# A change to a kernel

A Trainium2 kernel in Tile. Each change is traced through the code before it is run; then its result is given, and at the end why.

## The inputs

From the reference program:

~~~python
D_MODEL = 1024
BATCH = 1
SEQ = 256
DEPTH = 2
HEAD_DIM = 64
N_Q_A = 16
N_KV_A = 2
GROUP_A = N_Q_A // N_KV_A
WINDOW = 128
BLOCK = 128
N_H_B = 16
ROT_DIM = HEAD_DIM // 4
ROPE_THETA = 500000.0
D_FF = -(-8 * D_MODEL // (3 * 256)) * 256
N_MIXERS = 2
N_A = (DEPTH + 1) // 2
N_B = DEPTH // 2
QKV_A = (N_Q_A + 2 * N_KV_A) * HEAD_DIM
QKV_B = 3 * N_H_B * HEAD_DIM
EPS = 1e-6
DEPTH_2 = 1
D_MIX = D_MODEL
D_A = D_MIX // 2
D_B = D_MIX - D_A
N_HEADS_A = 8
HEAD_DIM_A = D_A // N_HEADS_A
N_GROUPS_B = 8
GROUP_DIM_B = D_B // N_GROUPS_B
CHUNK = 128
CONV_WIDTH = 31
D_IN = 2 * D_A + 2 * D_B
D_FF_2 = -(-8 * D_MODEL // (3 * 256)) * 256
N_MOD = 6
_drawn_inputs = setup_inputs
def setup_inputs(seed=0):
    out = dict(first_inputs(seed))
    for name, value in second_inputs(seed + 1).items():
        if name != "x":
            out[name + "_2"] = value
    return out
def setup_inputs(seed=0):
    import zlib
    import numpy as np
    out = dict(_drawn_inputs(seed))
    spreads = {}
    factors = {'ada_b': 3.793,
     'norm1_g': 4.121,
     'q_norm_a': 8.0,
     'k_norm_a': 8.0,
     'sinks_a': 6.178,
     'b_in_2': 6.057,
     'a_ln_g_2': 18.811,
     'a_ln_b_2': 43.473,
     'b_conv_b_2': 4.953,
     'b_gn_g_2': 7.866,
     'b_gn_b_2': 40.211,
     'out_norm_a_g_2': 3.547,
     'out_norm_b_g_2': 2.994,
     'a_spatial_b_2': 4.201,
     'norm2_g_2': 4.137,
     'ada_f_b_2': 2.717}
    for name, (base, spread) in spreads.items():
        noise = np.random.default_rng([zlib.crc32(name.encode()), seed]).standard_normal(out[name].shape)
        drawn = base * np.exp(spread * noise) if base else spread * noise
        out[name] = __import__('jax').numpy.asarray(drawn.astype(out[name].dtype))
    for name, factor in factors.items():
        out[name] = (out[name] * factor).astype(out[name].dtype)
    return out
~~~

## The kernel

This version passes the check below. Parts that the changes do not touch are left out, as marked.

~~~python
from contextlib import ExitStack
import numpy as np
import concourse.bass as bass
import concourse.tile as tile
from concourse import mybir
from concourse._compat import with_exitstack
F32 = mybir.dt.float32
F32R = mybir.dt.float32r
I32 = mybir.dt.int32
AF = mybir.ActivationFunctionType
ALU = mybir.AluOpType
PSUM = bass.MemoryType.PSUM
AX = mybir.AxisListType
P = 128
S = 256
D = 1024
KT = D // P
# ... lines 18 to 23 left out
LNEXP = "natural_log_exp_and_others"
SILU = "silu_and_others"
GELU = "gelu_and_others"
W = ("w", "wo", "wq")
SIGM = "sigmoid_and_others"
C_ID, C_ROPE, C_COL = 0, 128, 256
# ... lines 30 to 44 left out
def block_kernel(ctx: ExitStack, tc: tile.TileContext, T: dict, out: bass.AP):
# ... lines 46 to 48 left out
    const = ctx.enter_context(tc.tile_pool(name="const", bufs=1))
    raw_p = ctx.enter_context(tc.tile_pool(name="raw", bufs=NRAW))
    hl_p = ctx.enter_context(tc.tile_pool(name="hl", bufs=NHL))
    acc_p = ctx.enter_context(tc.tile_pool(name="accs", bufs=2))
    res = ctx.enter_context(tc.tile_pool(name="res", bufs=1))
    tmp = ctx.enter_context(tc.tile_pool(name="tmp", bufs=2))
    ps_p = ctx.enter_context(tc.tile_pool(name="ps", bufs=1, space=PSUM))
    cyc = {"tags": [0, 1, 2, 3], "used": [0, 0, 0, 0], "i": 0}
    held, adds, turns = [], [], []
# ... lines 58 to 66 left out
    def ps(name, tag=None, hold=False):
        if tag is None:
            tag = min((i for i in cyc["tags"] if i not in held), key=lambda i: cyc["used"][i])
        if any(e[0] == tag for e in adds):
            flush_adds()
        cyc["i"] += 1
        cyc["used"][tag] = cyc["i"]
        cyc["tag"] = tag
        if hold:
            held.append(tag)
        return ps_p.tile([P, 512], F32, tag=f"ps{tag}", name=name)
    def accs(name):
        return [ps_p.tile([P, 2, 256], F32, tag=f"acc{b}", name=f"{name}{b}") for b in range(4)]
    items = []
    state = {"dma": 0, "prep": 0, "half": 0}
    ready = []
    def issue_dma():
# ... lines 84 to 88 left out
        t = raw_p.tile([P, 2048], F32, tag="raw", name=f"raw{j}")
        v = t[:, :it["a"] * it["b"]].rearrange("p (a b) -> p a b", a=it["a"])
        if it["kind"] == "wo":
            for h, s in enumerate(it["src"]):
                sp.dma_start(v[64 * h:64 * h + 64], s)
        elif it["kind"] == "adaS":
            for g in range(2):
                sp.dma_start(t.rearrange("p (k g f) -> p k g f", k=8, g=2)[:, :, g], it["src"][:, :, g])
        else:
            sp.dma_start(v, it["src"])
        it["t"] = t
    def half(name):
        return (hl_p.tile([P, 1024], F32R, tag="hi", name="hi" + name),
                hl_p.tile([P, 1024], F32R, tag="lo", name="lo" + name))
    def split_w(hi, lo, src, later=None):
        act.activation(hi, src, AF.Copy)
        low = lambda: dve.tensor_tensor(lo, src, hi.bitcast(F32), op=ALU.subtract)
        low() if later is None else later.append(low)
    def prep_one(later=None, kinds=("adaS", "ada") + W):
        j = state["prep"]
        while j < state["dma"] and (items[j].get("done") or items[j]["kind"] not in kinds):
# ... lines 110 to 116 left out
        if kind == "wq":
            hi, lo = half(f"q{j}")
            for a in range(2):
                src = t[:, a * 512:(a + 1) * 512].rearrange("p (t d) -> p t d", d=64)
                oh, ol = (x.rearrange("p (t a d) -> p t a d", a=2, d=64)[:, :, a, :] for x in (hi, lo))
                split_w(oh, ol, src, later)
            hi2, lo2 = half(f"k{j}")
            split_w(hi2[:, :256], lo2[:, :256], t[:, D:1280], later)
            ready.append((hi, lo))
            ready.append((hi2, lo2))
        elif kind in W:
            h = state["half"]
            hi, lo = half(f"{j}_{h}")
            split_w(hi, lo, t[:, h * 1024:(h + 1) * 1024], later)
            ready.append(tuple(x.rearrange("p (a b) -> p a b", a=it["a"] // 2) for x in (hi, lo)))
# ... lines 132 to 138 left out
    def finish(it, later=None):
        it["done"] = True
        while state["prep"] < len(items) and items[state["prep"]].get("done"):
            state["prep"] += 1
            issue_dma() if later is None else later.append(issue_dma)
    def prep(n=3):
        n = min(n, NHL - len(ready))
        while n > 0:
            k = prep_one()
            if k is None:
                return
            n -= k in W
    def get():
        tick()
        while len(ready) < 2:
            if prep_one() is None:
                assert prep_one(kinds=("adap",)) is not None
        return ready.pop(0), ready.pop(0)
# ... lines 157 to 161 left out
    def wk(w, k, per, cols):
        hi, lo = w[k // per]
        return hi[:, k % per, cols], lo[:, k % per, cols]
    fillers = []
    def fill(n):
        for _ in range(min(n, len(fillers))):
            fillers.pop(0)()
# ... lines 169 to 171 left out
    invf, eps, halfpi, eps64 = (cst[:, C_COL + i:C_COL + i + 1] for i in range(4))
# ... lines 173 to 181 left out
    colC = const.tile([P, P], F32, name="colC")
# ... lines 183 to 187 left out
    C0, C1, C2, C3, C4, C5, C6, C7 = 0, 16, 32, 36, 40, 44, 48, 52
    cond = const.tile([P, 16], F32, name="cond")
    bias_of = {"f0": colC[:, C0:C0 + 8], "f1": colC[:, C0 + 8:C0 + 16]}
# ... lines 191 to 194 left out
    groups, mods, open_groups, gtag = {}, {}, [], {}
    ones32 = const.tile([P, 32], F32, name="ones32")
    sel2 = const.tile([P, 2], F32, name="sel2")
    def mod(key):
        while key not in mods:
            if adds or turns:
                tick()
            elif fillers:
                fill(1)
            elif prep_one() is None:
                assert prep_one(kinds=("adap",)) is not None
        return mods[key]
    def columns(key, rows4):
        m = const.tile([P, 8], F32, name=f"mod_{key}")
        row = tmp.tile([P, 256], F32, tag="h32", name="adarow", bufs=4)
        act.activation(row, rows4[:, :256], AF.Copy)
        def turn():
            r = ps(f"cols_{key}")
            for h in range(2):
                pe.transpose(r[:, h * P:(h + 1) * P], row[:, h * P:(h + 1) * P], ident)
            def add():
                dve.tensor_tensor(m.rearrange("p (q h) -> p h q", h=2),
                                  r[:, :256].rearrange("p (h x) -> p h x", h=2)[:, :, 0:P:32],
                                  bias_of[key].rearrange("p (q h) -> p h q", h=2), op=ALU.add)
                mods[key] = m
            adds.append((cyc["tag"], add))
        turns.append([2, turn])
    def ada_item(key, src, col0, j, c0, kind):
        on_pe = kind == "adap"
        def run(t):
            if j == 0:
                if key in ("02", "03"):
                    groups[key] = ps_p.tile([P, 512], F32, tag="acc0", name=f"accp_{key}")
                elif on_pe:
                    groups[key] = ps(f"accp_{key}", hold=True)
                else:
                    while len(open_groups) > 1:
                        fill(1)
                    open_groups.append(key)
                    groups[key] = acc_p.tile([P, 1024], F32, tag="acc", name=f"acc_{key}")
            g = groups[key]
            for k in range(2):
                i = c0 + 2 * j + k
                tk = t[:, k * 1024:(k + 1) * 1024]
                if on_pe:
                    for q in range(4):
                        pe.matmul(g[32 * q:32 * q + 32, :256], cond[:, i:i + 1].to_broadcast([P, 32]), tk[:, q * 256:(q + 1) * 256],
                                  start=(j == 0 and k == 0), stop=(j == 3 and k == 1), skip_group_check=True)
                elif j == 0 and k == 0:
                    dve.tensor_scalar(g, tk, cond[:, i:i + 1], None, op0=ALU.mult)
                else:
# ... lines 246 to 251 stand in the diff
                def reduce():
                    r = ps(f"red_{key}")
                    for q in range(4):
                        pe.matmul(r[32 * q:32 * q + 32, :256], ones32, g[:, q * 256:(q + 1) * 256], skip_group_check=True)
                    open_groups.remove(key)
                    columns(key, r)
                fillers.append(reduce)
            if j == 0 and on_pe and key not in ("02", "03"):
                gtag[key] = cyc["tag"]
        return dict(kind=kind, a=2, b=1024, run=run,
                    src=src[j * 256:(j + 1) * 256, col0:col0 + 1024].rearrange("(k p) n -> p k n", p=P))
    ada_w, wqkv = T["ada_w"], T["wqkv_a"][0]
    hh = [None] * KT
    def new_h(kt):
        hi = res.tile([P, 256], F32R, tag=f"hh{kt}", name=f"hh{kt}")
        lo = res.tile([P, 256], F32R, tag=f"hl{kt}", name=f"hl{kt}")
        return hi, lo
    opair = {}
    def new_o(t):
        if t % 2 == 0:
            for n in "hl":
                opair[n] = res.tile([P, 2, 256], F32R, tag=f"o{n}{t // 2}", name=f"o{n}{t // 2}")
        return opair["h"][:, t % 2], opair["l"][:, t % 2]
    def h_stage1(kt, A, r):
        t = tmp.tile([P, 256], F32, tag="h32", name="h32", bufs=4)
        dve.scalar_tensor_tensor(t, xk(kt), A, r, op0=ALU.mult, op1=ALU.mult)
        return t
    def h_stage2(kt, t, B):
        hi, lo = new_h(kt)
        act.activation(hi, t, AF.Identity, bias=B)
        dve.scalar_tensor_tensor(lo, t, B, hi.bitcast(F32), op0=ALU.add, op1=ALU.subtract)
        hh[kt] = (hi, lo)
    start_r = {}
    def adaS_run(kt):
        def run(t):
# ... lines 287 to 294 left out
            act.activation(row, pr[:, :P], AF.Copy)
            def finish():
                pm = ps(f"adaSp{kt}")
                pe.matmul(pm[:, 0:2], row, sel2)
                m = tmp.tile([P, 3], F32, tag="adaSm", name=f"adaSm{kt}")
                dve.tensor_tensor(m[:, 0:2], pm[:, 0:2], colA[:, A2 + kt:A2 + kt + 9:8], op=ALU.add)
                dve.scalar_tensor_tensor(m[:, 2:3], m[:, 1:2], 1.0, colA[:, A3 + kt:A3 + kt + 1],
                                         op0=ALU.add, op1=ALU.mult)
# ... lines 303 to 306 left out
    def adaS_item(kt):
        return dict(kind="adaS", a=8, b=256, run=adaS_run(kt),
                    src=ada_w[0].rearrange("(k p) (g f) -> p k g f", p=P, f=D)[:, :, 0:2, kt * P:(kt + 1) * P])
    def wq_item(kt):
        return dict(kind="wq", a=1, b=1280, src=wqkv[kt * P:(kt + 1) * P, :].rearrange("p (a b) -> p a b", a=1))
    items += [adaS_item(0), wq_item(0), adaS_item(1)]
    for kt in range(1, KT):
        items.append(wq_item(kt))
        if kt + 1 < KT:
            items.append(adaS_item(kt + 1))
    def kp(w, c0, kind="w"):
        return dict(kind=kind, a=8, b=256, src=w[:, c0:c0 + 256].rearrange("(k p) n -> p k n", p=P))
    def rp(w, r):
        return dict(kind="w", a=2, b=1024, src=w[r * 256:(r + 1) * 256, :].rearrange("(k p) n -> p k n", p=P))
    seq = []
    wo = T["wo_a"][0]
    for j in range(4):
        seq.append(dict(kind="wo", a=2, b=1024,
                        src=[wo[o + j * P:o + (j + 1) * P, :].rearrange("(k p) n -> p k n", p=64) for o in (0, 512)]))
# ... lines 326 to 334 left out
    n_b1 = len(seq)
    for j in range(4):
        for part in range(3):
            seq.append(kp(T["wqkv_b"][0], part * D + j * 256, "w" if j + part else "wr"))
    for j in range(4):
        seq.append(rp(T["wo_b"][0], j))
    n_ffn1 = len(seq)
    ffn_seq(T["w_gate"][1], 0, T["w_up"][1], 0, T["w_down"][1])
# ... lines 343 to 349 stand in the diff
    ffn_seq(wfi, 0, wfi, FF, T["w_ffn_out_2"][0])
    n_end = len(seq)
    plan = []
    def place(keys, at, kind="ada"):
        for i, pos in enumerate(at):
            key = keys[i // 4]
            if key[0] == "f":
                src, g, c0 = T["ada_f_w_2"], int(key[1]), 8
            elif key[0] == "2":
                src, g, c0 = T["ada_w_2"][0], int(key[1]), 8
            else:
                src, g, c0 = ada_w[int(key[0])], int(key[1]), 0
            plan.append((pos, ada_item(key, src, g * D, i % 4, c0, kind)))
    def spread(keys, lo, hi, kind="ada"):
        n = 4 * len(keys)
        place(keys, [lo + (hi - lo) * (i + 0.5) / n for i in range(n)], kind)
# ... lines 366 to 372 stand in the diff
    pi = 0
    for n, s in enumerate(seq):
        while pi < len(plan) and plan[pi][0] <= n:
            items.append(plan[pi][1])
            pi += 1
        items.append(s)
# ... lines 379 to 383 left out
    def resid_bank(b, acc, g):
        for i in range(2):
            n = 2 * b + i
            dve.scalar_tensor_tensor(xT[b][:, i], acc[b][:, i], g[:, n:n + 1], xT[b][:, i],
                                     op0=ALU.mult, op1=ALU.add)
# ... lines 389 to 394 left out
        if b == 2:
            s2 = tmp.tile([P, 2, 256], F32, tag="sqs", name="sqs", bufs=1)
            dve.tensor_tensor(s2, nst[0], nst[1], op=ALU.add)
            nst["s"] = s2
        elif b == 3:
            dve.tensor_tensor(nst["s"], nst["s"], nst[2], op=ALU.add)
            nst["l"] = sq
        nst[b] = sq
    def rstd_of(pm, shape, tag):
        r = tmp.tile(shape, F32, tag=tag, name=tag)
        act.activation(r, pm, AF.Ln, bias=eps)
        act.activation(r, r, AF.Exp, scale=-0.5)
        return r
    def on_pe(n=1):
        tick()
        for _ in range(n):
            prep_one(kinds=("adap",))
    def mean_sq(f1=1, f2=2):
        pm = ps("msq")
        fill(f1)
        for i, (t, j) in enumerate(((nst["s"], 0), (nst["s"], 1), (nst["l"], 0), (nst["l"], 1))):
            pe.matmul(pm[:, :256], ones1k, t[:, j], start=(i == 0), stop=(i == 3))
        r = rstd_of(pm[:, :256], [P, 256], "rstd")
        fill(f2)
        return r
    def norm_h(r, A, B):
        ts_ = {}
        for kt in range(KT + 1):
            if kt < KT:
                ts_[kt] = h_stage1(kt, A[:, kt:kt + 1], r)
            if kt > 0:
                h_stage2(kt - 1, ts_[kt - 1], B[:, kt - 1:kt])
    def scale_cols(name, sc, gain):
# ... lines 428 to 436 stand in the diff
    def chunk_nat(o, w):
        for tb in range(2):
            t = slice(tb * P, tb * P + P)
            for k in range(KT):
                mm3(o[:, tb * 256:(tb + 1) * 256], hh[k][0][:, t], hh[k][1][:, t], wk(w, k, 4, slice(0, 256)),
                    k == 0, k == KT - 1)
    def chunk_down(acc, w, hs, first, last, tail):
        if not last:
            for k in range(2):
# ... lines 446 to 451 stand in the diff
                    for k in range(2):
                        mm3(acc[b][:, n % 2], *wk(w, k, 1, slice(n * P, (n + 1) * P)), hs[k], False, k == 1)
                tail(b)
    def advance(acc, hs, order, gkey, skey, ckey, name, gain, first=False):
        act.preload_act_table_set(LNEXP)
        g, B = mod(gkey), mod(skey)
        A = scale_cols(name, mod(ckey), gain)
        prep(2)
        w = get()
# ... lines 461 to 464 left out
        def scaled(b):
            for i in range(2):
                act.activation(ax[b][:, i, :256], xT[b][:, i], AF.Copy, scale=A[:, 2 * b + i:2 * b + i + 1])
        for b in order[:3]:
            new_ax(b)
        for j, b in enumerate(order):
            for n in (2 * b, 2 * b + 1):
                for k in range(2):
                    mm3(acc[b][:, n % 2], *wk(w, k, 1, slice(n * P, (n + 1) * P)), hs[k], first, k == 1)
            if j == 3:
                new_ax(b)
            for i in range(2):
                n = 2 * b + i
                dve.scalar_tensor_tensor(xT[b][:, i], acc[b][:, i], g[:, n:n + 1], xT[b][:, i],
                                         op0=ALU.mult, op1=ALU.add)
# ... lines 480 to 487 left out
            if j == 2:
                s2 = tmp.tile([P, 2, 256], F32, tag="sqs", name="sqs", bufs=1)
                dve.tensor_tensor(s2, sq[0], sq[1], op=ALU.add)
            elif j == 3:
                dve.tensor_tensor(s2, s2, sq[2], op=ALU.add)
        prep(2)
        it = next(x for x in items[state["prep"]:] if x["kind"] == "wr")
        wc = it["t"].rearrange("p (k n) -> p k n", k=KT)
        pp = [ps_p.tile([P, 512], F32, tag=f"acc{order[n]}", name=f"pa{n}") for n in range(2)]
        for b in order:
            for i in range(2):
                for n in range(2):
                    pe.matmul(pp[n][:, :258], wc[:, 2 * b + i, n * P:(n + 1) * P], ax[b][:, i],
                              start=b == order[0] and i == 0, stop=b == order[3] and i == 1, skip_group_check=True)
            if b == order[0]:
                fill(2)
                pm = ps("msq")
                for i, t in enumerate((s2[:, 0], s2[:, 1], sq[3][:, 0], sq[3][:, 1])):
                    pe.matmul(pm[:, :256], ones1k, t, start=(i == 0), stop=(i == 3))
                r = rstd_of(pm[:, :256], [P, 256], "rstd")
        finish(it)
        norm_h(r, A, B)
        fill(2)
        return pp, r
    def evac(p, r):
        t = tmp.tile([P, 256], F32, tag="h32", name="pr", bufs=4)
        dve.tensor_tensor(t, p[:, :256], r, op=ALU.mult)
# ... lines 515 to 517 left out
    def ffn(start, hooks={}):
        pend = None
        for i in range(NCH):
# ... lines 521 to 523 left out
            if i == 0:
                pp, r = start
                act.preload_act_table_set(SILU)
                for n in range(2):
                    t, c = evac(pp[n], r)
                    act.activation(sg[:, n * 256:(n + 1) * 256], t, AF.Silu, bias=c)
            else:
                w = get()
                pg = ps("pg")
                chunk_mm(pg, w, False)
                act.activation(sg, pg, AF.Silu)
            prep()
            w = get()
            pu = ps("pu")
            chunk_mm(pu, w, i == 0)
            m = res.tile([P, 2, 256], F32, tag=f"ol{2 + i % 2}", name="m")
            m2 = m.rearrange("p a b -> p (a b)")
            for n in range(2):
                s = slice(n * 256, n * 256 + 256)
                dve.tensor_tensor(m2[:, s], sg[:, s], pu[:, s], op=ALU.mult)
# ... lines 544 to 546 left out
            prep()
            if i == 1:
                acc = accs("ff")
            if pend is not None:
                chunk_down(acc, get(), pend, i == 1, False, None)
                prep()
            pend = [(mh[:, k], ml[:, k]) for k in range(2)]
        return acc, pend
    with tc.manual_schedule():
        xn0 = [acc_p.tile([P, 1024], F32, tag="acc", name=f"xn{j}") for j in range(2)]
        act.dma_start(stA[A0:A0 + 8, :], rows(T["c"][0]))
        act.dma_start(stA[A1:A1 + 8, :], rows(T["c_2"][0]))
        act.preload_act_table_set(SILU)
# ... lines 560 to 580 left out
        for c, n in ((C2, "b_conv_b_2"), (C3, "b_gn_g_2"), (C4, "b_gn_b_2"), (C5, "out_norm_a_g_2"), (C6, "out_norm_b_g_2")):
# ... lines 582 to 600 left out
        ssq = tmp.tile([P, 2], F32, tag="lv", name="ssq", bufs=1)
        junk = hl_p.tile([P, 1024], F32R, tag="hi", name="junk").bitcast(F32)
        px = accs("px")
        act.activation(junk, xn0[0], AF.Square, accum_out=ssq[:, 0:1])
        act.activation(cond, colA[:, 0:16], AF.Silu)
# ... lines 606 to 609 left out
        dve.tensor_scalar(ang, posf, invf, None, op0=ALU.mult)
        dve.tensor_scalar(posf, ang, 1.0 / TWO_PI, MAGIC, op0=ALU.mult, op1=ALU.add)
        dve.tensor_scalar(posf, posf, -MAGIC, None, op0=ALU.add)
# ... lines 613 to 615 left out
        for cc in (c1, c2, c3):
            dve.scalar_tensor_tensor(ang, posf, -cc, ang, op0=ALU.mult, op1=ALU.add)
# ... lines 618 to 622 left out
        act.activation(cosT, ang, AF.Sin, scale=-1.0, bias=halfpi)
        act.preload_act_table_set(LNEXP)
        for j in range(2):
            for kt in range(KT):
# ... lines 627 to 633 left out
        act.activation(ssq, ssq, AF.Ln, scale=1.0 / D, bias=eps)
        act.activation(ssq, ssq, AF.Exp, scale=-0.5)
        prep_one()
        pm = ps("rrow")
        for j in range(2):
            dg = tmp.tile([P, P], F32, tag="h32", name="rdiag", bufs=4)
            dve.tensor_scalar(dg, ident, ssq[:, j:j + 1], None, op0=ALU.mult)
            pe.matmul(pm[:, j * P:(j + 1) * P], ones1k, dg)
        start_r["r"] = tmp.tile([P, 256], F32, tag="rstd", name="rstd0")
        act.activation(start_r["r"], pm[:, :256], AF.Copy, scale=float(D))
# ... lines 644 to 651 left out
        cyc["tags"] = [0, 1, 2]
        for kt in range(KT):
            w = get()
            for n in range(2):
                mm3(kv[:, n * 256:(n + 1) * 256], *(x[:, n * P:(n + 1) * P] for x in w[1]), hh[kt],
                    kt == 0 and n == 0, kt == KT - 1)
            if kt + 1 < KT:
                start_r[kt + 1]()
                prep_one()
            for t in range(8):
                mm3(qacc[t // 2][:, t % 2], *(x[:, t * P:(t + 1) * P] for x in w[0]), hh[kt],
                    kt == 0 and t % 2 == 0, kt == KT - 1)
            if kt + 2 < KT:
                prep_one()
            if kt == 3:
                pt = ps("stCt")
                pe.transpose(pt[:, :54], stC[:54, :], ident[:54, :54])
                dve.tensor_copy(colC[:, :54], pt[:, :54])
            if kt == 5:
# ... lines 671 to 679 left out
                pool.tensor_scalar(cosG, cosT, colC[:, C7:C7 + 1], 0.0, op0=ALU.mult, op1=ALU.add)
                Pg = tmp.tile([P, P], F32, tag="rp2", name="Pg", bufs=1)
                pool.tensor_scalar(Pg, ropeP, colC[:, C7:C7 + 1], 0.0, op0=ALU.mult, op1=ALU.add)
# ... lines 683 to 688 left out
                pool.tensor_scalar(nsnk, snk2, -1.0, 0.0, op0=ALU.mult, op1=ALU.add)
# ... lines 690 to 696 left out
        qR = [tmp.tile([P, 2, 256], F32, tag=f"qR{b}", name=f"qR{b}", bufs=1) for b in range(4)]
        fac = tmp.tile([P, 8, 4], F32, tag="fac", name="fac", bufs=1)
        nfac = tmp.tile([P, 8, 4], F32, tag="nfac", name="nfac", bufs=1)
        def rope1(b):
            src = qacc[b].rearrange("p a b -> p (a b)")
# ... lines 702 to 706 left out
        def rope2(b, qs, sq):
            def bank(i):
                return ps_p.tile([P, 512], F32, tag=f"acc{i}", name="rope")
# ... lines 710 to 729 left out
        pm, pr = ps("kms"), ps("krot")
# ... lines 731 to 761 left out
        def stage_max(t, scs):
# ... lines 763 to 765 left out
            for a in range(2):
                sm = tmp.tile([P, 3 * P], F32, tag=("az", "spl")[a], name=f"sm{a}", bufs=3)
                for qb, s in QB:
                    c = 2 * qb + a
                    dve.tensor_tensor_reduce(sm[:, s], scs[a][:, s], mask[:, s], 1.0, NEG,
                                             op0=ALU.add, op1=ALU.max, accum_out=m4[:, c:c + 1])
                sms.append(sm)
            stat[t] = (m4, sms)
        def stage_bias(t):
            m4, sms = stat[t]
            nb = tmp.tile([P, 4], F32, tag="nb", name="nb")
            dve.tensor_tensor(nb, m4, nfac[:, t], op=ALU.mult)
            dve.tensor_tensor(nb, nb, nsnk[:, 4 * t:4 * t + 4], op=ALU.min)
            es = tmp.tile([P, 4], F32, tag="es", name="es")
            dve.tensor_tensor(es, nb, snk2[:, 4 * t:4 * t + 4], op=ALU.add)
            stat[t] = (nb, es, sms)
        def stage_exp(t):
            nb, es, sms = stat[t]
            l4 = tmp.tile([P, 4], F32, tag="l4", name="l4")
            act.activation(es, es, AF.Exp)
            for a in range(2):
                for qb, s in QB:
                    c = 2 * qb + a
                    act.activation(sms[a][:, s], sms[a][:, s], AF.Exp, scale=fac[:, t, c:c + 1], bias=nb[:, c:c + 1],
                                   accum_out=l4[:, c:c + 1])
            stat[t] = (l4, es, sms)
        def stage_scale(t):
            l4, es, sms = stat[t]
            l = tmp.tile([P, 4], F32, tag="lsum", name="lsum")
            dve.tensor_tensor(l, l4, es, op=ALU.add)
            rl = tmp.tile([P, 4], F32, tag="rl", name="rl")
            dve.reciprocal(rl, l)
            for a in range(2):
                for qb, s in QB:
                    c = 2 * qb + a
                    if SC[a]:
                        dve.tensor_scalar(sms[a][:, s], sms[a][:, s], rl[:, c:c + 1], None, op0=ALU.mult)
                    else:
                        act.activation(sms[a][:, s], sms[a][:, s], AF.Copy, scale=rl[:, c:c + 1])
        def stage_tr(t):
            _, _, sms = stat.pop(t)
            pts = []
            for a in range(2):
# ... lines 809 to 812 left out
                act.activation(ptb, pp[:, :3 * P], AF.Copy)
                pts.append(ptb)
            ptr_[t] = pts
        def stage_pv(t):
# ... lines 817 to 822 left out
            hi, lo = new_o(t)
            act.activation(hi, po[:, :256], AF.Copy)
            dve.tensor_tensor(lo, po[:, :256], hi.bitcast(F32), op=ALU.subtract)
            oA[t] = (hi, lo)
        yacc, wo_q = [], []
        def wo_chunk(j):
            box = {}
            def piece(k, n0):
                def f():
                    if not yacc:
                        yacc.extend(accs("ya"))
                    if not box:
                        box["w"] = get()
# ... lines 836 to 843 left out
        on_pe(2)
        scs = stage_scores(0)
        later = []
        order = ("a", "a", "w", "", "w", "", "w", "w", "", "")
        for t in range(10):
# ... lines 849 to 858 left out
            if t < 3:
                on_pe()
# ... lines 861 to 878 left out
            for what in order[t]:
                if what == "a":
                    on_pe()
# ... lines 882 to 895 left out
        act.activation(identr, ident, AF.Copy)
# ... lines 897 to 902 left out
        act.activation(smask, gen, AF.Copy)
# ... lines 904 to 908 left out
        act.activation(tri, gen[:, 0:2 * P], AF.Copy)
        ntri, nones = tri[:, 0:P], tri[:, P:2 * P]
        oB = [None] * 8
        def group_steps(g, qg, kg, vg, zalloc):
            st = {}
            def s1(h):
                def f():
                    zt = st["z", h] = zalloc(h)
                    sl = slice((h % 2) * 64, (h % 2) * 64 + 64)
                    q, k = qg[:, h // 2], kg[:, h // 2]
                    pe.matmul(zt[:, 0:256], k[sl, 0:P], q[sl, :], start=True, stop=False, skip_group_check=True)
                    pe.matmul(zt[:, 256:384], k[sl, P:256], q[sl, P:256], start=False, stop=False, skip_group_check=True)
                    pe.matmul(zt[:, 0:384], identr, smask, start=False, stop=False, skip_group_check=True)
                    az = tmp.tile([P, 384], F32, tag="az", name="az", bufs=3)
                    act.activation(az, zt[:, :384], AF.Abs)
                    act.activation(az, az, AF.Exp, scale=-1.0)
                    act.activation(az, az, AF.Ln, bias=1.0)
                    dve.scalar_tensor_tensor(az, zt[:, :384], 0.0, az, op0=ALU.max, op1=ALU.add)
                    sh = tmp.tile([P, 384], F32R, tag="spl", name="sph", bufs=3)
                    sl_ = tmp.tile([P, 384], F32R, tag="spll", name="spll", bufs=2)
                    split_w(sh, sl_, az)
                    st["sp", h] = (sh, sl_)
                return f
            def s2(h):
                def f():
                    zt = st["z", h]
                    for i, s in enumerate(st["sp", h]):
                        pe.matmul(zt[:, :384], ntri, s, start=False, stop=False, skip_group_check=True)
                        pe.matmul(zt[:, P:256], nones, s[:, 256:384], start=False, stop=(i == 1), skip_group_check=True)
                    am = tmp.tile([P, 384], F32, tag="am", name="am", bufs=3)
                    act.activation(am, zt[:, :384], AF.Exp)
                    st["am", h] = am
                return f
            def s3(h):
                def f():
                    if h % 2 == 0:
                        st["po"] = ps("pob")
                    po, am = st["po"], st["am", h]
                    sl = slice((h % 2) * 64, (h % 2) * 64 + 64)
                    cs = slice(h * 64, h * 64 + 64)
                    pe.matmul(po[sl, :256], vg[:, 0, cs], am[:, 0:256], start=True, stop=False, skip_group_check=True)
                    pe.matmul(po[sl, P:256], vg[:, 1, cs], am[:, 256:384], start=False, stop=True, skip_group_check=True)
                    if h % 2 == 1:
                        t = 2 * g + h // 2
                        hi, lo = new_o(t)
                        act.activation(hi, po[:, :256], AF.Copy)
# ... lines 955 to 961 stand in the diff
        def run_steps(n):
# ... lines 963 to 968 stand in the diff
                    t, c = evac(start[0][n], start[1])
                    act.activation(qg[:, n], t, AF.Identity, bias=c)
                    act.activation(qg[:, n], qg[:, n], AF.Copy, scale=0.125)
            else:
                w = get()
# ... lines 974 to 992 stand in the diff
            vg = tmp.tile([P, 2, 256], F32, tag="vg", name="vg")
            act.activation(vg.rearrange("p a b -> p (a b)"), pvv, AF.Copy)
# ... lines 995 to 1009 stand in the diff
            pool.memset(ypad[i][:, 0:30], 0.0)
        wsT = res.tile([P, 8, P], F32, tag="wsT", name="wsT")
        bsT = tmp.tile([P, 4, P], F32, tag="vg", name="bsT")
        brow = [tmp.tile([P, 512], F32, tag="kg" if i < 2 else "vg", name=f"brow{i}") for i in range(3)]
        wsn = []
        def spatial_load():
            wsn[:] = [tmp.tile([P, 4, P], F32, tag=f"qR{i}", name=f"wsn{i}", bufs=1) for i in range(2)]
# ... lines 1017 to 1020 left out
            pool.dma_start(brow[0], T["b_in_2"][0, 512:1024].partition_broadcast(P))
            pool.dma_start(brow[1], T["a_ln_g_2"][0].partition_broadcast(P))
            pool.dma_start(brow[2], T["a_ln_b_2"][0].partition_broadcast(P))
        def spatial_turn():
            for h2 in range(2):
# ... lines 1026 to 1028 left out
                act.activation(wsT[:, 4 * h2:4 * h2 + 4].rearrange("p a b -> p (a b)"), pw, AF.Copy)
# ... lines 1030 to 1033 left out
        act.preload_act_table_set(SIGM)
        conv_q = []
        yc = [tmp.tile([P, 2, 256], F32, tag=f"yc{i}", name=f"yc{i}", bufs=1) for i in range(2)]
        def ycv(i):
            return yc[i // 2][:, i % 2]
        def taps(n):
            for _ in range(min(n, len(conv_q))):
                i, j = conv_q.pop(0)
                w = colD[:, 4 * j + i:4 * j + i + 1]
                src = ypad[i][:, j:j + S]
                if j == 0:
                    dve.tensor_scalar(ycv(i), src, w, colC[:, C2 + i:C2 + i + 1], op0=ALU.mult, op1=ALU.add)
                else:
                    dve.scalar_tensor_tensor(ycv(i), src, w, ycv(i), op0=ALU.mult, op1=ALU.add)
        def conv_pe(i):
            pc = ps("pc")
            for j in range(31):
# ... lines 1051 to 1061 stand in the diff
        for j in range(2):
            if j == 0:
                vals = []
                for n in range(2):
                    t, c = evac(start[0][n], start[1])
                    dve.tensor_tensor(c, c, binc(8 + n), op=ALU.add)
                    vals.append((t, c))
            else:
                w = get()
                pval = ps("pval")
# ... lines 1072 to 1078 stand in the diff
            sgt = tmp.tile([P, 512], F32, tag="sg", name="sgt")
            for n in range(2):
                i = 2 * j + n
# ... lines 1082 to 1113 stand in the diff
            pe.matmul(pm, bd64, y2)
            dve.tensor_tensor(y2, y2, pm, op=ALU.subtract)
            sq = tmp.tile([P, 512], F32, tag="qg", name="gsq")
            act.activation(sq, y2, AF.Square)
            return sq
        def gn2(j, sq):
            y2 = yc[j].rearrange("p a b -> p (a b)")
            pm2 = ps("gvar")
# ... lines 1122 to 1185 stand in the diff
        chunk_down(acc, get(), [oB[4], oB[5]], False, False, None)
        prep()
        start = advance(acc, [oB[6], oB[7]], (0, 1, 2, 3), "22", "23", "24", "A2_2", colB[:, B3:B3 + 8])
        acc, pend = ffn(start)
        act.preload_act_table_set(LNEXP)
        g = mod("25")
        chunk_down(acc, get(), pend, False, True, lambda b: resid_bank(b, acc, g))
        r = mean_sq()
        A = scale_cols("A_f", mod("f1"), colB[:, B4:B4 + 8])
        Bf = mod("f0")
        ob = [acc_p.tile([P, 1024], F32, tag="acc", name=f"ob{j}") for j in range(2)]
        for b in range(4):
            po = ps("pout")
            for i in range(2):
                kt = 2 * b + i
                t = h_stage1(kt, A[:, kt:kt + 1], r)
                act.activation(t, t, AF.Identity, bias=Bf[:, kt:kt + 1])
                for j in range(2):
                    pe.transpose(po[:, j * 256 + i * P:j * 256 + (i + 1) * P], t[:, j * P:(j + 1) * P], ident)
            for j in range(2):
# ... lines 1206 to 1208 left out
                else:
                    act.activation(o, po[:, 256:512], AF.Copy)
# ... lines 1211 to 1219 left out
def kernel(**inputs):
# ... lines 1221 to 1224 left out
    for name in _INS:
        a = np.ascontiguousarray(inputs[name])
        arrays[f"in_{name}_dram"] = a
        T[name] = nc.dram_tensor(f"in_{name}_dram", a.shape, mybir.dt.from_np(a.dtype), kind="ExternalInput").ap()
    c = constants()
    arrays["const_dram"] = c
    T["const"] = nc.dram_tensor("const_dram", c.shape, F32, kind="ExternalInput").ap()
# ... lines 1232 to 1236 left out
~~~

## The check

Each version is built for the chip and then run in the instruction-level simulator with its race detector on. The run must end, and the outputs must be finite and agree with the reference within bounds. A version can fail by a data race, a semaphore race, a deadlock, NaN or inf, wrong values, a read of memory that it has not written, or a refusal by the build. The simulator fills memory that was never written with NaN and refuses most reads of bytes that still belong to an earlier tile. Tile gives a tile its slot at its first write; tiles of one tag take their slots in the order in which the code first writes them, while other ready work may be reordered; a deadlock over slots is found when the kernel is built.

## Change 1, to the kernel above

~~~diff
--- before.py
+++ after.py
@@ -246,6 +246,7 @@
                     dve.scalar_tensor_tensor(g, tk, cond[:, i:i + 1], g, op0=ALU.mult, op1=ALU.add)
             if j == 3 and on_pe:
                 if key not in ("02", "03"):
+                    cyc["used"][gtag[key]] = cyc["i"]
                     held.remove(gtag.pop(key))
                 columns(key, g)
             elif j == 3:
@@ -343,7 +344,7 @@
     n_b2 = len(seq)
     for c0 in (1024, 1536, 1280, 1792, 512, 768, 0, 256):
         seq.append(kp(T["w_in_2"][0], c0, "wr" if c0 == 1024 else "w"))
-    for j in range(4):
+    for j in (2, 3, 0, 1):
         seq.append(rp(T["w_out_2"][0], j))
     n_ffn2 = len(seq)
     wfi = T["w_ffn_in_2"][0]
@@ -366,7 +367,7 @@
     place(["02", "03"], [0] * 8, "adap")
     place(["04"], (1, 2, 2, 3))
     spread(["05", "10", "11", "12", "13"], n_ffn0 + 2, n_b1 - 5)
-    spread(["14", "15", "20", "21"], n_b1 + 1, n_ffn1 - 3, "adap")
+    place(["14", "15", "20", "21"], [n_b1 + i for i in (3, 3, 4, 5, 6, 6, 7, 8, 9, 9, 10, 11, 12, 12, 13, 14)], "adap")
     spread(["22", "23", "24", "25"], n_ffn1 + 3, n_b2 - 4)
     spread(["f0", "f1"], n_ffn2 + 3, n_end - 6)
     plan.sort(key=lambda e: e[0])
@@ -428,9 +429,9 @@
         a = const.tile([P, KT], F32, name=name)
         dve.scalar_tensor_tensor(a, sc, 1.0, gain, op0=ALU.add, op1=ALU.mult)
         return a
-    def chunk_mm(o, w, kouter):
+    def chunk_mm(o, w, kouter, ns=(0, 1)):
         order = ([(k, n) for k in range(KT) for n in range(2)] if kouter else
-                 [(k, n) for n in range(2) for k in range(KT)])
+                 [(k, n) for n in ns for k in range(KT)])
         for k, n in order:
             mm3(o[:, n * 256:(n + 1) * 256], *wk(w, k, 4, slice(n * P, (n + 1) * P)), hh[k],
                 k == 0 and (n == 0 or not kouter), k == KT - 1)
@@ -446,6 +447,8 @@
                 for n in range(8):
                     mm3(acc[n // 2][:, n % 2], *wk(w, k, 1, slice(n * P, (n + 1) * P)), hs[k],
                         first and k == 0 and n % 2 == 0, False)
+                if tail and k == 0:
+                    tail(k)
         else:
             for b in range(4):
                 for n in (2 * b, 2 * b + 1):
@@ -955,7 +958,7 @@
                         dve.tensor_tensor(lo, po[:, :256], hi.bitcast(F32), op=ALU.subtract)
                         oB[t] = (hi, lo)
                 return f
-            return [s1(0), s1(1), s2(0), s1(2), s2(1), s3(0), s1(3), s2(2), s3(1), s2(3), s3(2), s3(3)]
+            return [s1(0), s1(1), s2(0), s2(1), s1(2), s1(3), s3(0), s3(1), s2(2), s2(3), s3(2), s3(3)]
         def zacc(h):
             return ps_p.tile([P, 512], F32, tag=f"acc{h}", name="zacc")
         steps = []
@@ -963,6 +966,7 @@
             for _ in range(min(n, len(steps))):
                 steps.pop(0)()
         for g in range(4):
+            run_steps(2)
             qg = tmp.tile([P, 2, 256], F32, tag="qg", name="qg")
             if g == 0:
                 for n in range(2):
@@ -974,19 +978,19 @@
                 pq = ps("pq")
                 chunk_mm(pq, w, False)
                 act.activation(qg.rearrange("p a b -> p (a b)"), pq, AF.Copy, scale=0.125)
-            run_steps(2)
             prep()
-            on_pe()
-            run_steps(2)
+            run_steps(4)
+            if g > 0:
+                on_pe()
             w = get()
             pk = ps("pk")
             chunk_mm(pk, w, g == 0)
             kg = tmp.tile([P, 2, 256], F32, tag="kg", name="kg")
             act.activation(kg.rearrange("p a b -> p (a b)"), pk, AF.Copy)
-            run_steps(2)
             prep()
-            on_pe()
-            run_steps(2)
+            run_steps(4)
+            if g > 0:
+                on_pe()
             w = get()
             pvv = ps("pvv")
             chunk_nat(pvv, w)
@@ -995,15 +999,14 @@
             run_steps(2)
             prep()
             on_pe(2)
-            run_steps(99)
             steps = group_steps(g, qg, kg, vg, (lambda h: ps("zps")) if g == 3 else zacc)
         acc = accs("yb")
+        run_steps(2)
         for j in range(3):
-            run_steps(2)
-            chunk_down(acc, get(), [oB[2 * j], oB[2 * j + 1]], j == 0, False, None)
-            run_steps(2)
+            chunk_down(acc, get(), [oB[2 * j], oB[2 * j + 1]], j == 0, False, (lambda k: run_steps(2)) if j == 2 else None)
+            run_steps(4 if j < 2 else 0)
             prep()
-        run_steps(99)
+            on_pe()
         start = advance(acc, [oB[6], oB[7]], (0, 1, 2, 3), "12", "13", "14", "A2_1", colA[:, A5 + 8:A5 + 16])
         ypad = [tmp.tile([P, 30 + S], F32, tag=("az", "az", "az", "spl")[i], name=f"yp{i}", bufs=3) for i in range(4)]
         for i in range(4):
@@ -1051,11 +1054,17 @@
                 dt, nb = (("rp0", 1), ("adaS", 2), ("rp1", 1), ("adaS", 2), ("rp2", 1))[j % 5]
                 dg = tmp.tile([P, P], F32, tag=dt, name="dg", bufs=nb)
                 w = colD[:, 4 * j + i:4 * j + i + 1]
-                if j % 2 == 0:
+                if j % 3 == 2:
                     act.activation(dg, ident, AF.Copy, scale=w)
                 else:
                     pool.tensor_scalar(dg, ident, w, 0.0, op0=ALU.mult, op1=ALU.add)
                 pe.matmul(pc[:, :256], dg, ypad[i][:, j:j + S], start=(j == 0), stop=(j == 30))
+                if j in (10, 20):
+                    prep(1)
+                if j % 2 == 1:
+                    taps(1)
+            return pc
+        def conv_out(i, pc):
             act.activation(ycv(i), pc[:, :256], AF.Identity, bias=colC[:, C2 + i:C2 + i + 1])
         def binc(c):
             return colC[:, C1 + c:C1 + c + 1]
@@ -1072,7 +1081,7 @@
                 chunk_mm(pval, w, False)
                 vals = [(pval[:, n * 256:(n + 1) * 256], binc(10 + n)) for n in range(2)]
             prep()
-            taps(8)
+            taps(4)
             w = get()
             pgt = ps("pgt")
             chunk_mm(pgt, w, j == 0)
@@ -1082,32 +1091,43 @@
                 s = slice(n * 256, n * 256 + 256)
                 act.activation(sgt[:, s], pgt[:, s], AF.Sigmoid, bias=binc(12 + i))
                 dve.scalar_tensor_tensor(ypad[i][:, 30:], *vals[n], sgt[:, s], op0=ALU.add, op1=ALU.mult)
-            prep()
             if j == 0:
                 conv_q = [(i, jj) for jj in range(31) for i in (0, 1)]
-            taps(8)
-        act.preload_act_table_set(GELU)
+            else:
+                act.preload_act_table_set(GELU)
+            prep()
+            taps(4)
         v2 = [acc_p.tile([P, 512], F32, tag="acc", name=f"v2{i}") for i in range(2)]
+        pcs = {}
         for j in range(2):
             w = get()
             pvv = ps("pv2")
             chunk_nat(pvv, w)
+            prep(2)
+            for tb in range(2):
+                dve.tensor_tensor(v2[tb][:, j * 256:(j + 1) * 256], pvv[:, tb * 256:(tb + 1) * 256],
+                                  brow[0][:, j * 256:(j + 1) * 256], op=ALU.add)
             for tb in range(2):
                 vv = v2[tb][:, j * 256:(j + 1) * 256]
-                dve.tensor_tensor(vv, pvv[:, tb * 256:(tb + 1) * 256], brow[0][:, j * 256:(j + 1) * 256], op=ALU.add)
                 act.activation(vv, vv, AF.Gelu)
-            prep()
-            taps(8)
-        conv_pe(2)
-        uT = [tmp.tile([P, 2, 256], F32, tag=f"qR{j}", name=f"uT{j}", bufs=1) for j in range(2)]
-        st6 = tmp.tile([P, 2, 6], F32, tag="st6", name="st6", bufs=1)
-        mv = tmp.tile([P, 2, 2], F32, tag="mv", name="mv", bufs=1)
+            if j == 1:
+                act.preload_act_table_set(LNEXP)
+                st6 = tmp.tile([P, 2, 6], F32, tag="st6", name="st6", bufs=1)
+                mv = tmp.tile([P, 2, 2], F32, tag="mv", name="mv", bufs=1)
+                for tb in range(2):
+                    dve.bn_stats(st6[:, tb], v2[tb])
+                    dve.bn_aggr(mv[:, tb], st6[:, tb])
+                lv = tmp.tile([P, 2], F32, tag="lv", name="lv", bufs=1)
+                act.activation(lv, mv[:, :, 1], AF.Ln, bias=eps)
+                act.activation(lv, lv, AF.Exp, scale=-0.5)
+            taps(6)
+            pcs[2 + j] = conv_pe(2 + j)
+            conv_out(2 + j, pcs[2 + j])
+        taps(99)
         for tb in range(2):
-            dve.bn_stats(st6[:, tb], v2[tb])
-            dve.bn_aggr(mv[:, tb], st6[:, tb])
-        taps(8)
-        conv_pe(3)
-        taps(99)
+            dve.tensor_scalar(v2[tb], v2[tb], mv[:, tb, 0:1], lv[:, tb:tb + 1], op0=ALU.subtract, op1=ALU.mult)
+            dve.tensor_tensor(v2[tb], v2[tb], brow[1], op=ALU.mult)
+            dve.tensor_tensor(v2[tb], v2[tb], brow[2], op=ALU.add)
         def gn1(j):
             pm = ps("gmean")
             y2 = yc[j].rearrange("p a b -> p (a b)")
@@ -1122,64 +1142,68 @@
             pe.matmul(pm2, bd64, sq)
             r = rstd_of(pm2, [P, 512], "sg")
             dve.tensor_tensor(y2, y2, r, op=ALU.mult)
-        def half_norm(src, gcols, t0):
+        def norm_sum(src):
             pm = ps("hms")
             for j in range(2):
                 sq = tmp.tile([P, 2, 256], F32, tag="sq", name="sqh")
                 act.activation(sq, src[j], AF.Square)
                 for n in range(2):
                     pe.matmul(pm[:, :256], ones512, sq[:, n], start=(j == 0 and n == 0), stop=(j == 1 and n == 1))
+            return pm
+        def norm_apply(src, pm, gcols, t0):
             r = rstd_of(pm[:, :256], [P, 256], "rstd")
             for i in range(4):
                 h = tmp.tile([P, 256], F32, tag="h32", name="h32", bufs=4)
                 dve.scalar_tensor_tensor(h, src[i // 2][:, i % 2], colC[:, gcols + i:gcols + i + 1], r,
                                          op0=ALU.mult, op1=ALU.mult)
-                t = t0 + i
-                hi, lo = new_o(t)
+                hi, lo = new_o(t0 + i)
                 split_w(hi, lo, h)
-                oB[t] = (hi, lo)
+                oB[t0 + i] = (hi, lo)
+        uT = [tmp.tile([P, 2, 256], F32, tag=f"qR{j}", name=f"uT{j}", bufs=1) for j in range(2)]
         ya = [tmp.tile([P, 2, 256], F32, tag=f"qR{2 + j}", name=f"ya{j}", bufs=1) for j in range(2)]
-        for j in range(2):
-            w = get()
-            pu = ps("pu2")
-            chunk_mm(pu, w, False)
+        def gelu_u(j, pu):
             for n in range(2):
                 act.activation(uT[j][:, n], pu[:, n * 256:n * 256 + 256], AF.Gelu, bias=binc(2 * j + n))
-            if j == 1:
-                act.preload_act_table_set(LNEXP)
-            prep()
-        lv = tmp.tile([P, 2], F32, tag="lv", name="lv", bufs=1)
-        act.activation(lv, mv[:, :, 1], AF.Ln, bias=eps)
-        act.activation(lv, lv, AF.Exp, scale=-0.5)
-        for tb in range(2):
-            dve.tensor_scalar(v2[tb], v2[tb], mv[:, tb, 0:1], lv[:, tb:tb + 1], op0=ALU.subtract, op1=ALU.mult)
-            dve.tensor_tensor(v2[tb], v2[tb], brow[1], op=ALU.mult)
-            dve.tensor_tensor(v2[tb], v2[tb], brow[2], op=ALU.add)
+        w = get()
+        pu0 = ps("pu2")
+        chunk_mm(pu0, w, False, (0,))
         gq = [gn1(j) for j in range(2)]
+        chunk_mm(pu0, w, False, (1,))
         for j in range(2):
             gn2(j, gq[j])
+        prep(2)
+        act.preload_act_table_set(SILU)
+        w = get()
+        pu1 = ps("pu2")
+        chunk_mm(pu1, w, False)
+        for i in range(4):
+            act.activation(ycv(i), ycv(i), AF.Silu, scale=colC[:, C3 + i:C3 + i + 1], bias=colC[:, C4 + i:C4 + i + 1])
+        act.preload_act_table_set(GELU)
+        pm = norm_sum(yc)
+        gelu_u(0, pu0)
+        gelu_u(1, pu1)
+        act.preload_act_table_set(LNEXP)
         for j in range(2):
-            pm = ps("mix")
+            pmx = ps("mix")
             for n in range(2):
                 for hf in range(2):
                     h = 4 * j + 2 * n + hf
                     for cb in range(2):
-                        pe.matmul(pm[hf * 64:hf * 64 + 64, n * 256 + cb * P:n * 256 + (cb + 1) * P],
+                        pe.matmul(pmx[hf * 64:hf * 64 + 64, n * 256 + cb * P:n * 256 + (cb + 1) * P],
                                   v2[cb][:, h * 64:h * 64 + 64], wsT[:, h], start=(n == 0 and cb == 0),
                                   stop=(n == 1 and cb == 1), skip_group_check=True)
             for n in range(2):
                 bsb = bsT[:, 2 * j + n:2 * j + n + 1, :].to_broadcast([P, 2, P])
                 t4 = ya[j][:, n].rearrange("p (c t) -> p c t", c=2)
-                dve.tensor_tensor(t4, pm[:, n * 256:(n + 1) * 256].rearrange("p (c t) -> p c t", c=2), bsb, op=ALU.add)
+                dve.tensor_tensor(t4, pmx[:, n * 256:(n + 1) * 256].rearrange("p (c t) -> p c t", c=2), bsb, op=ALU.add)
+        norm_apply(yc, pm, C6, 0)
+        for j in range(2):
             dve.tensor_tensor(ya[j], ya[j], uT[j], op=ALU.mult)
-        half_norm(ya, C5, 0)
-        act.preload_act_table_set(SILU)
-        for i in range(4):
-            act.activation(ycv(i), ycv(i), AF.Silu, scale=colC[:, C3 + i:C3 + i + 1], bias=colC[:, C4 + i:C4 + i + 1])
-        act.preload_act_table_set(LNEXP)
         acc = accs("yo")
+        prep(2)
         chunk_down(acc, get(), [oB[0], oB[1]], True, False, None)
-        half_norm(yc, C6, 4)
+        pm = norm_sum(ya)
+        norm_apply(ya, pm, C5, 4)
         prep()
         chunk_down(acc, get(), [oB[2], oB[3]], False, False, None)
         prep()
~~~

### Trace

1. Hunks in order.
- H1: `cyc["used"][gtag[key]] = cyc["i"]`, which changes the PSUM tag choice after a held group is released.
- H2: the `w_out_2` row chunks arrive as (2, 3, 0, 1).
- H3: new positions for the "adap" items 14, 15, 20, 21.
- H4: `chunk_mm` gains `ns`.
- H5: `chunk_down` calls `tail(k)` after k == 0 when it is not the last chunk.
- H6: new `group_steps` order; touches tags az, spl, spll, am, ps, acc.
- H7 to H9: `run_steps` and `on_pe` counts in the g loop and the yb loop.
- H10: `conv_pe` gains `prep`, `taps`, a new engine split and `conv_out`.
- H11, H12: `taps` counts, table preloads, LayerNorm statistics moved into the j loop, tag "lv".
- H13: `half_norm` split in two; `pu0`, `pu1`, `pm`, `pmx` on rotating PSUM tags; `oB` order.

2. H2 against H13. Do weight rows match activations? `norm_apply(yc, pm, C6, 0)` puts the B half in oB[0..3], which meets chunks 2 and 3 (rows 512 to 1023). `norm_apply(ya, pm, C5, 4)` puts the A half in oB[4..7], which meets chunks 0 and 1. The `chunk_down` of oB[2], oB[3] comes second, oB[4], oB[5] third, oB[6], oB[7] in `advance`. The pairing holds.

3. H7 to H9, step counts. For g ≥ 1 the loop runs 2 + 4 + 4 + 2 = 12 steps, the whole list of group g−1, before `steps` is rebound. After g = 3: 2, then 4 after j = 0, 4 after j = 1, and 2 through `tail` at j = 2, again 12. oB[4], oB[5] exist from group 2; oB[6] is set by step 8 (s3(1)) and oB[7] by step 12, before `advance`. Nothing is dropped.

4. qg, kg, vg have two buffers. qg(g) takes the slot of qg(g−2), whose s1 readers were all emitted in trip g−1. vg(g) likewise follows the s3 steps of g−2. These close.

5. H6, SBUF tags. "spll" has bufs=2: s1(0), s1(1) fill both, s2(0), s2(1) read them, then s1(2), s1(3) reuse them. "am" has bufs=3: am0, am1, then s3(0), s3(1) before am2, am3. No slot is awaited by an earlier instruction.

6. H6, PSUM rotation for g = 3, where z uses `ps("zps")`. The value of `cyc["tags"]` after `[0, 1, 2]` is reset, if at all, in lines left out. The passing order bounds it: z0, z1, z2, po, z3 are allocated, with z0 dead before po, and z3 allocated while z2 and po are live. With three tags a, b, c: z0=a, z1=b, z2=c, po=a, z3=b (z1 dead after s2(1)), po2=c after s2(2). So the passing code fits three or four tags.
New order: z0, z1, s2(0), s2(1), z2, z3, po, s2(2), s2(3), po2. With three tags: a, b, c, a, po=b, po2=c, which is safe because z2 is dead by s3(2). With four tags it is safe as well. The new `on_pe()` calls add allocations in between, so these need tracing.

7. H3 with `on_pe`. `prep_one(kinds=("adap",))` only runs items already issued by DMA. Key 21 sits at n_b1+12, 12, 13, 14; sequence items 12 to 15 are `wo_b`. Key 20 sits at 9, 9, 10, 11. A group opens with `ps(..., hold=True)` and the tag leaves the rotation; its close queues `turn`, which calls `ps("cols_...")` from `tick`, whose body is left out. Four-tag case: after `run_steps(2)` z0, z1 are live. Before them `on_pe(2)` may run the turn for key 20: pvv=a, group 2's po=b, cols=c, 21's group possibly held on d; then z0=a, z1=b. Then s2(0), s2(1), z2=c, z3=a. At j = 1, po=b, s3(1), s2(2), s2(3), and all z are dead. po2 takes c, and a later cols takes a. No live tile is displaced in this ordering. H1 marks the released tag as recent, so the `row` copy has time; it only delays reuse.

8. H10, `taps` inside `conv_pe`. `conv_q` holds only i in (0, 1), writing yc[0]; `conv_out` writes yc[1]. `taps(4)` at j = 0 before `conv_q` is filled pops nothing. `conv_q` is rebound in the same function scope that `taps` closes over. `taps(99)` drains the rest before gn1. `pc` is live across `prep(1)`, which handles W and "ada" kinds; an "ada" close only appends to `fillers`, so no `ps` call falls inside the group. `AF.Copy` is in every table set, as the Trainium skill, ScalarE: Activation LUTs, states for cheap functions.

9. `prep` depth. `n = min(n, NHL - len(ready))` ignores halves still in use by the current w. In H13: `w = get()`, `chunk_mm(pu0, w, False, (0,))`, gn1, then `(1,)`; no `prep` lies between, and `prep(2)` comes after. `mm3` start: `k == 0 and (n == 0 or not kouter)` is true at k = 0 for n = 1, clearing the bits of the bank after n = 0 has finished; the data stay, as the Trainium skill, PSUM — Partial Sum Buffer, states. The unsplit call did the same sequence in one bank.

10. H13, PSUM lifetimes. Allocation order: pu0, gmean, gmean, gvar, gvar, pu1, hms, mix, mix. pu0 is read only at `gelu_u(0, pu0)`, after hms. `ps("pu2")` is called without `hold`. Four tags, least recently used first: pu0=a, gmean0=b, gmean1=c, gvar0=d, gvar1=a. With three tags: pu0=a, b, c, gvar0=a. In both cases a gvar tile needs the tag of pu0 while pu0 is unread. With more tags, up to eight by adding the acc banks: `ps` names tags `ps{tag}` and `accs` holds four banks, so at most four ps tags exist in the 8 banks. `used` has four entries, which confirms this. The gn2 line `pm2 = ps("gvar")` is printed, and gn1's `pm = ps("gmean")` too.

11. Following step 10. `ps_p` has bufs=1, so gvar1's first write, `pe.matmul(pm2, bd64, sq)`, waits for the release of pu0, which needs `gelu_u(0, pu0)` on ACT. The data dependencies of `gelu_u(0)` are only pu0, colC and the uT[0] slot (tag qR0), so a free scheduler could hoist it. The kernel runs under `tc.manual_schedule()`, and the explicit table preloads and interleaving indicate program order per engine. On ACT, `rstd_of(pm2)` of gn2(1) precedes `gelu_u(0)` and needs the gvar1 matmul. The cycle is: matmul gvar1 → release pu0 → gelu_u(0) → earlier ACT `Ln` of pm2 → matmul gvar1.

12. Does extra rotation rescue it? Any further `ps` call from `get()`/`tick` only advances the rotation sooner. A held tag shrinks it. Did the passing code ever rely on such an overlap? There pu was consumed at once, and gmean, gvar were short-lived. The lines between 1030 and 1033 are left out; they cannot add a fifth tag. Could a be skipped? `min` over `used` picks the oldest unheld tag, which after three more allocations is pu0's.

13. Could hoisting break the cycle? If ready work were reordered, `gelu_u(0)` would move ahead of gn2(1)'s `Ln`. Then pu1=b, hms=c, mix0=d, mix1=a; pm (c) is read in `norm_apply` with no further `ps` call, which is safe. So pu0 is the single conflict, and the result depends on whether ACT order is fixed. `manual_schedule` points to fixed order.

14. Remaining: "lv" bufs=1 follows ssq, long dead; mv and lv are written before the v2 normalisation, which precedes the mix. uT takes qR0, qR1 after wsn, read in `spatial_turn` earlier.

15. Weighing. The value paths, step counts and SBUF tags close. The one fault is pu0's bank being requested by `ps("gvar")` before its reader, which sits behind the gvar consumer on ACT. The forecast is a slot deadlock found at build, with a pass possible only if the Gelu is hoisted.

Verdict before the run: it deadlocks (chance of passing: 30 in 100).

### Result

The version deadlocked.

~~~text
DeadlockException: Deadlock detected!
Tile raw179_8677 (needed by I-8678, InstDMACopy from kernel.py::98) is waiting for a slot of tag 'raw' of pool 'raw' (bufs=5); all of that tag's slots are held by raw174_8064, raw175_8133, raw176_8204, raw177_8269, raw178_8448.
Tile gvar_8667 (needed by I-8668, InstMatmult from kernel.py::1142) is waiting for a slot of tag 'ps1' of pool 'ps' (bufs=1); all of that tag's slots are held by pu2_8602.
If the tiles on a line above must be live at the same time, raise bufs= for their tag or give some of them another tag.
  line 1257, in kernel: with tile.TileContext(nc) as tc:
~~~

## Trying a fix

Steps 10 and 11 found this: gvar_8667 is the second `gvar`, and its matmul I-8668 wants `ps1`, still owned by pu2_8602, which is `pu0`. The waiting raw179_8677 follows from the blocked engines. A repair must keep `pu0` out of the rotation until `gelu_u(0, pu0)`; `hold=True` does that.

~~~diff
--- before.py
+++ after.py
@@ -1166,5 +1166,6 @@
                 act.activation(uT[j][:, n], pu[:, n * 256:n * 256 + 256], AF.Gelu, bias=binc(2 * j + n))
         w = get()
-        pu0 = ps("pu2")
+        pu0 = ps("pu2", hold=True)
+        pu0_tag = cyc["tag"]
         chunk_mm(pu0, w, False, (0,))
         gq = [gn1(j) for j in range(2)]
@@ -1182,4 +1183,5 @@
         pm = norm_sum(yc)
         gelu_u(0, pu0)
+        held.remove(pu0_tag)
         gelu_u(1, pu1)
         act.preload_act_table_set(LNEXP)
~~~

With four tags, `pu0` keeps a; the means and variances take b, c, d, b, then `pu1` c and `hms` d. After the release the mixes take a and b, so `pm` on d survives until `norm_apply`. Three tags also close. The raw wait should go with the PSUM cycle. The risk is a fault after this point that the deadlock hid, or a race or wrong value anywhere, since the first build never reached the simulator. Chance of passing: 80 in 100.

The patched version passed the check.

The pass confirms that taking `pu0` out of the rotation cures the deadlock; the version was not run on a chip. The raw wait went too, as forecast. `pu0` keeps its bank, so the other `ps` tiles share one tag fewer until `held.remove(pu0_tag)`. The hold is one mend and not the only one, although the try says that a repair must keep `pu0` out of the rotation. Allocating `pu0` directly from `ps_p` with `tag="acc0"`, which no printed line uses from the last `evac` of `start` to `accs("yo")`, is another candidate. With three tags the first `gvar` would already have asked for the tag of `pu0`, so reading `gvar_8667` as the second means that four rotate. The numbers fit this: if tiles and instructions share one count, the 65 from `pu2_8602` to `gvar_8667` hold the two `gn1`, the first `gn2` and three matmuls for each of the 16 `mm3` calls, though the body of `mm3` is left out.

## Why change 1 failed

The rule, from the code and the message: a one-slot tag cannot be written again while a reader of its old tile stands behind a consumer of the new tile. `ps` picks the tag with the smallest mark in `used` among those that are not held, whether or not its tile has been read. The earlier kernel was protected because each `pu` met its Gelu straight after `chunk_mm`, with no `ps` call between.

On a chip. The build stops while the instructions are being ordered, so no program exists and nothing reaches a chip.

The trace in hindsight. Step 10 decided it by listing the allocations between `pu0 = ps("pu2")` and `gelu_u(0, pu0)`; step 11 closed the cycle through ScalarE.

The result settles the doubt of steps 11 and 13: the build did not hoist the Gelu past the `Ln` of `gn2`. Step 10 covered both three and four tags.

Steps 6 and 7 rested on left-out lines (the reset of `cyc["tags"]`, the body of `tick`), and the tag walk in step 7 was one guessed ordering. Step 11 inferred fixed ScalarE order from `tc.manual_schedule()` without its definition. Step 8 reasoned only from the close of an "ada" group: the opening of one can call `fill(1)` while two groups are open, and a `reduce` run there calls `ps`. So its reason does not by itself rule out a `ps` call inside the group of `pc`. The trace named no second fault, and the patched version passed without showing one.

To carry over. When a change moves the reader of a tile from a rotating one-slot allocator further down, or puts more allocations before that reader, count the allocations between the tile's own and its last read against the number of tags that are not held. If the tag comes round, check whether that reader waits, through its engine's order or through data, for anything that needs the new tile.
